# A change to a kernel

A Trainium2 kernel in Tile. Each change is traced through the code before it is run; then its result is given, and at the end why.

## The inputs

From the reference program:

~~~python
D_MODEL = 1024
BATCH = 1
SEQ = 1024
DEPTH = 1
D_MIX = D_MODEL
D_RWKV = D_MIX // 2
D_CONV = D_MIX - D_RWKV
HEAD_DIM = 64
N_RWKV_HEADS = D_RWKV // HEAD_DIM
N_CONV_GROUPS = D_CONV // HEAD_DIM
W_LORA = 32
A_LORA = 32
V_LORA = 32
G_LORA = 96
CONV_WIDTH = 31
FFN_CONV_WIDTH = 3
D_FF = 2816
GLU_COLS = 2 * D_CONV
RWKV_COLS = 3 * D_RWKV + W_LORA + A_LORA + G_LORA
COLS_FIRST = GLU_COLS + RWKV_COLS
COLS_REST = COLS_FIRST + V_LORA
RMS_EPS = 1e-6
LN_EPS = 1e-5
GN_EPS = 64e-5
kernel_name = "rwkv7_conformer_hymba_convffn_trunk"
_drawn_inputs = setup_inputs
def setup_inputs(seed: int = 0) -> dict:
    key = jax.random.key(seed)
    ks = iter(jax.random.split(key, 40))
    f32 = jnp.float32
    def nrm(shape, scale):
        return jax.random.normal(next(ks), shape, f32) * scale
    def unif(shape, lo, hi):
        return jax.random.uniform(next(ks), shape, f32, lo, hi)
    L, Lr = DEPTH, DEPTH - 1
    return {
        "x": nrm((BATCH, SEQ, D_MODEL), 1.0),
        "w_in_first": nrm((D_MODEL, COLS_FIRST), D_MODEL ** -0.5),
        "mu_first": unif((RWKV_COLS,), 0.0, 1.0),
        "w_in_rest": nrm((Lr, D_MODEL, COLS_REST), D_MODEL ** -0.5),
        "mu_rest": unif((Lr, RWKV_COLS + V_LORA), 0.0, 1.0),
        "vres_v0": nrm((Lr, D_RWKV), 0.5),
        "vres_up": nrm((Lr, V_LORA, D_RWKV), 0.1),
        "decay_w0": unif((L, D_RWKV), -6.0, 1.0),
        "decay_up": nrm((L, W_LORA, D_RWKV), 0.1),
        "iclr_a0": nrm((L, D_RWKV), 0.5),
        "iclr_up": nrm((L, A_LORA, D_RWKV), 0.1),
        "gate_up": nrm((L, G_LORA, D_RWKV), G_LORA ** -0.5),
        "k_k": 0.85 + nrm((L, D_RWKV), 0.05),
        "k_a": 1.0 + nrm((L, D_RWKV), 0.05),
        "r_k": nrm((L, N_RWKV_HEADS, HEAD_DIM), 0.1),
        "lnx_g": 1.0 + nrm((L, D_RWKV), 0.05),
        "lnx_b": nrm((L, D_RWKV), 0.01),
        "cconv_w": nrm((L, CONV_WIDTH, D_CONV), CONV_WIDTH ** -0.5),
        "cconv_b": nrm((L, D_CONV), 0.01),
        "cln_g": 1.0 + nrm((L, D_CONV), 0.05),
        "cln_b": nrm((L, D_CONV), 0.01),
        "w_out": nrm((L, D_MIX, D_MODEL), D_MIX ** -0.5),
        "norm_pre_mix": 1.0 + nrm((L, D_MODEL), 0.05),
        "norm_post_mix": 1.0 + nrm((L, D_MODEL), 0.05),
        "norm_pre_ffn": 1.0 + nrm((L, D_MODEL), 0.05),
        "norm_post_ffn": 1.0 + nrm((L, D_MODEL), 0.05),
        "ffn_up": nrm((L, D_MODEL, 2 * D_FF), D_MODEL ** -0.5),
        "ffn_conv_w": nrm((L, FFN_CONV_WIDTH, 2 * D_FF), FFN_CONV_WIDTH ** -0.5),
        "ffn_conv_b": nrm((L, 2 * D_FF), 0.01),
        "ffn_down": nrm((L, D_FF, D_MODEL), D_FF ** -0.5),
    }
def setup_inputs(seed=0):
    import zlib
    import numpy as np
    out = dict(_drawn_inputs(seed))
    spreads = {}
    factors = {'decay_up': 3.732, 'lnx_b': 8.0, 'cconv_b': 4.803, 'cln_b': 8.0, 'ffn_conv_b': 7.022}
    for name, (base, spread) in spreads.items():
        noise = np.random.default_rng([zlib.crc32(name.encode()), seed]).standard_normal(out[name].shape)
        drawn = base * np.exp(spread * noise) if base else spread * noise
        out[name] = __import__('jax').numpy.asarray(drawn.astype(out[name].dtype))
    for name, factor in factors.items():
        out[name] = (out[name] * factor).astype(out[name].dtype)
    return out
~~~

## The kernel

This version passes the check below.

~~~python
import math
from contextlib import ExitStack, contextmanager
from types import SimpleNamespace
import numpy as np
import concourse.bacc as bacc
import concourse.bass as bass
import concourse.mybir as mybir
import concourse.tile as tile
from concourse.bass_utils import run_bass_kernel_spmd
F32 = mybir.dt.float32
F32R = mybir.dt.float32r
BF16 = mybir.dt.bfloat16
AF = mybir.ActivationFunctionType
ALU = mybir.AluOpType
AX = mybir.AxisListType
PSUM = bass.MemoryType.PSUM
DRAM = bass.MemoryType.DRAM
P = 128
SEQ = 1024
D = 1024
KT = D // P
HALF = 512
QUARTER = 256
CH = 64
NCH = QUARTER // CH
NH = 8
D_RWKV = 512
D_CONV = 512
W_LORA = 32
A_LORA = 32
G_LORA = 96
CONV_W = 31
D_FF = 2816
FT = D_FF // P
GLU = 2 * D_CONV
RMS_EPS = 1e-6
LN_EPS = 1e-5
GN_EPS = 64e-5
DECAY = math.exp(-0.5)
POOL_LO = 0
WB = (2, 2, 2)
BUFS = {"rk": 4, "v": 2, "wa": 1, "gd": 1, "pt": 6, "l8": 5, "d": 1, "cb": 5, "r": 3,
        "bvg": 2, "y": 1, "mixr": 1, "co": 6, "c": 4, "cacc": 1, "t2": 2}
PRIO = {"rwkv": 1000, "norm": 200000, "conv": 300000, "proj": 400000}
PARAMS = [
    ("mu_r", 4), ("mu_k", 4), ("mu_v", 4), ("mu_wa", 1), ("mu_g", 1),
    ("k_k", 4), ("k_a", 4), ("r_k", 4), ("lnx_g", 4), ("lnx_b", 4),
    ("w0", 4), ("a0", 4), ("cb", 4), ("cln_g", 4), ("cln_b", 4),
    ("pre_mix", 8), ("pre_ffn", 8), ("cw", 4 * CONV_W),
    ("fw", 3 * 2 * FT), ("fb", 2 * FT),
]
POFF = {}
_o = 0
for _n, _c in PARAMS:
    POFF[_n] = _o
    _o += _c
NPAR = _o
CONSTS = [("ident", 128), ("blk", 128), ("mask", 65), ("scan", 256)]
COFF = {}
_o = 0
for _n, _c in CONSTS:
    COFF[_n] = (_o, _o + _c)
    _o += _c
NCONST = _o
def constants():
    c = np.zeros((P, NCONST), np.float32)
    def put(name, v):
        c[:, COFF[name][0]:COFF[name][1]] = v
    i = np.arange(P)
    put("ident", np.eye(P))
    put("blk", (i[:, None] // 64) == (i[None, :] // 64))
    put("mask", (i[:, None] % CH) <= np.arange(-1, CH)[None, :])
    put("scan", (np.arange(QUARTER) % CH != 0)[None, :])
    return c
class Trunk:
    def __init__(self, ctx, tc, a):
        self.ctx, self.tc, self.nc, self.a = ctx, tc, tc.nc, a
        self.at = dict(PRIO)
        self.n = self.nw = 0
        self.pool_lo = 0
    def nm(self, s):
        self.n += 1
        return f"{s}_{self.n}"
    @contextmanager
    def stream(self, name):
        old, self.tc.cur_priority = self.tc.cur_priority, self.at[name]
        yield
        self.at[name], self.tc.cur_priority = self.tc.cur_priority, old
    def bank(self, tag="pb"):
        return self.psum.tile([P, 512], F32, tag=tag, bufs=self.banks[tag], name=self.nm(tag))
    def tl(self, tag, shape, dt=F32):
        return self.mix.tile(shape, dt, tag=tag, bufs=BUFS[tag], name=self.nm(tag))
    def par(self, name, j, n=P):
        c = POFF[name] + j
        return self.params[:n, c:c + 1]
    def con(self, name):
        return self.const[:, COFF[name][0]:COFF[name][1]]
    def mm(self, out, lhsT, rhs, start=True, stop=True, skip=False):
        return self.nc.tensor.matmul(out, lhsT, rhs, start=start, stop=stop, skip_group_check=skip)
    def after(self, i, first):
        self.tc.add_manual_dep(
            i.ins, first.ins.name,
            mybir.DependencyInfo(mybir.DependencyClass.NoSync, mybir.DependencyReason.DATA),
            reason="the bank's first matmul clears it")
    def transpose(self, out, in_, n=P):
        self.nc.tensor.transpose(out, in_, self.con("ident")[:n, :n])
    def rstd(self, out, ssum, scale, eps, tag="var"):
        n = out.shape[1]
        v = self.small.tile([P, 8], F32, tag=tag, name=self.nm("var"))
        self.nc.vector.tensor_scalar(v[:, :n], ssum, scale, eps, ALU.mult, ALU.add)
        self.nc.gpsimd.tensor_tensor(out, v[:, :n], self.mhalf[:, :n], ALU.pow)
    def split(self, hi, lo, src, pool=False):
        self.nc.scalar.copy(hi, src)
        eng = self.nc.gpsimd if pool else self.nc.vector
        eng.tensor_tensor(lo, src, hi.bitcast(F32), ALU.subtract)
    def weight(self, src, shape):
        with self.tc.high_priority():
            raw = self.wp.tile(shape, F32, tag="wr", bufs=WB[0], name=self.nm("wr"))
            self.nc.sync.dma_start(raw, src)
            hi = self.wp.tile(shape, F32R, tag="wh", bufs=WB[1], name=self.nm("wh"))
            lo = self.wp.tile(shape, F32R, tag="wl", bufs=WB[2], name=self.nm("wl"))
            self.nw += 1
            self.split(hi, lo, raw, self.nw % 4 < self.pool_lo)
        return hi, lo
    def setup(self):
        nc, tc, ctx, a = self.nc, self.tc, self.ctx, self.a
        pool = lambda name, **kw: ctx.enter_context(tc.tile_pool(name=name, bufs=1, **kw))
        self.cp = pool("const")
        self.small = ctx.enter_context(tc.tile_pool(name="small", bufs=6))
        self.wp = ctx.enter_context(tc.tile_pool(name="wp", bufs=1))
        self.hp = ctx.enter_context(tc.tile_pool(name="hp", bufs=2 * KT))
        self.dp = pool("dram", space=DRAM)
        cp = self.cp
        self.params = cp.tile([P, NPAR], F32, name="params")
        nc.sync.dma_start(self.params, a["params"])
        self.const = cp.tile([P, NCONST], F32, name="const")
        nc.sync.dma_start(self.const, a["consts"])
        self.mhalf = cp.tile([P, 8], F32, name="mhalf")
        nc.gpsimd.memset(self.mhalf, -0.5)
        self.mixd = self.dp.tile([SEQ, D], F32, name="mixd")
        self.x1d = self.dp.tile([SEQ, D], F32, name="x1d")
        self.ssq = cp.tile([P, 8, 4], F32, name="ssq")
    def setup_mixer(self, ctx):
        nc, tc, a = self.nc, self.tc, self.a
        pool = lambda name, bufs=1: ctx.enter_context(tc.tile_pool(name=name, bufs=bufs))
        cp = pool("mconst")
        self.mix = pool("mix")
        self.psum = ctx.enter_context(tc.tile_pool(name="psum", bufs=1, space=PSUM))
        self.banks = {"pb": 2, "pn": 1, "pe": 2}
        self.xs = [self.psum.tile([P, 512], F32, name=f"xs{g}") for g in range(2)]
        self.Y = self.psum.tile([P, 512], F32, name="Y")
        self.lora = cp.tile([P, 2, D_RWKV], F32, name="lora")
        nc.sync.dma_start(self.lora, a["lora"])
        n = POFF["k_k"]
        self.omu = cp.tile([P, n], F32, name="omu")
        nc.vector.tensor_scalar(self.omu, self.params[:, :n], -1.0, 1.0, ALU.mult, ALU.add)
        ka = POFF["k_a"]
        self.hw0 = cp.tile([P, 8], F32, name="hw0")
        nc.vector.tensor_scalar(self.hw0, self.params[:, POFF["w0"]:POFF["w0"] + 8], 0.5, None, ALU.mult)
        self.ka = cp.tile([P, 8], F32, name="ka")
        ka = self.params[:, POFF["k_a"]:POFF["k_a"] + 4]
        nc.vector.tensor_scalar(self.ka[:, 0:4], ka, 0.5, None, ALU.mult)
        nc.vector.tensor_scalar(self.ka[:, 4:8], ka, -0.5, 1.0, ALU.mult, ALU.add)
        self.hcw = cp.tile([P, 4 * CONV_W], F32, name="hcw")
        nc.vector.tensor_scalar(self.hcw, self.params[:, POFF["cw"]:POFF["cw"] + 4 * CONV_W], 0.5, None, ALU.mult)
        self.carry = cp.tile([P, n], F32, name="carry")
        self.ccarry = cp.tile([P, 4, CONV_W - 1], F32, name="ccarry")
    def channels(self, rows, gname, hs, toks):
        nc = self.nc
        n = len(rows) * P
        per = 512 // n
        for k0 in range(0, KT, per):
            ps = self.bank("pn")
            for i in range(per):
                k = k0 + i
                for t, row in enumerate(rows):
                    o = (k % 4) * P
                    self.transpose(ps[:, i * n + t * P:i * n + (t + 1) * P], row[k // 4][:, o:o + P])
            for i in range(per):
                g = self.par(gname, k0 + i)
                hi, lo = hs[k0 + i]
                pv = ps[:, i * n:(i + 1) * n]
                nc.scalar.activation(hi[:, toks], pv, AF.Copy, scale=g)
                nc.vector.scalar_tensor_tensor(lo[:, toks], pv, g, hi[:, toks].bitcast(F32), ALU.mult, ALU.subtract)
    def pairs(self, what):
        return [tuple(self.hp.tile([P, HALF], F32R, tag="h", name=self.nm(what)) for _ in range(2))
                for _ in range(KT)]
    def norm_rows(self, h, rows):
        nc = self.nc
        for t, row in enumerate(rows):
            rs = slice(h * HALF + t * P, h * HALF + (t + 1) * P)
            ss = self.small.tile([P, 4], F32, tag="ss", name=self.nm("ss"))
            for j in range(2):
                nc.sync.dma_start(row[j], self.a["x"][rs, j * 512:(j + 1) * 512])
                junk = self.tl("pt", [P, 512])
                nc.scalar.activation(junk, row[j], AF.Square, accum_out=ss[:, j:j + 1])
            nc.vector.tensor_tensor(ss[:, 2:3], ss[:, 0:1], ss[:, 1:2], ALU.add)
            self.rstd(ss[:, 3:4], ss[:, 2:3], 1.0 / D, RMS_EPS)
            for j in range(2):
                nc.scalar.activation(row[j], row[j], AF.Copy, scale=ss[:, 3:4])
    def project(self, src, m, hs):
        ps = self.bank()
        for j in range(2):
            wh, wl = self.weight(src[j], [P, 4, m])
            for kk in range(4):
                hi, lo = hs[4 * j + kk]
                first, last = j == 0 and kk == 0, j == 1 and kk == 3
                self.mm(ps[:m], wh[:, kk], hi, start=first, stop=False)
                self.mm(ps[:m], wh[:, kk], lo, start=False, stop=False)
                self.mm(ps[:m], wl[:, kk], hi, start=False, stop=last)
        return ps
    def shift(self, ps, out, mu, h, n=P):
        nc = self.nc
        m = self.params[:n, mu:mu + 1]
        with self.tc.high_priority():
            nc.scalar.activation(out, ps[:n], AF.Copy, scale=self.omu[:n, mu:mu + 1])
            if h == 1:
                nc.vector.scalar_tensor_tensor(
                    out[:, 0:1], self.carry[:n, mu:mu + 1], m, out[:, 0:1], ALU.mult, ALU.add)
            else:
                nc.vector.tensor_copy(self.carry[:n, mu:mu + 1], ps[:n, HALF - 1:HALF])
            nc.vector.scalar_tensor_tensor(
                out[:, 1:], ps[:n, :HALF - 1], m, out[:, 1:], ALU.mult, ALU.add)
    def wa_in(self, h, hs, st):
        nc = self.nc
        ps = self.project(self.a["w_wa"], 64, hs)
        wa = self.tl("wa", [64, HALF])
        self.shift(ps, wa, POFF["mu_wa"], h, 64)
        nc.scalar.activation(wa[:W_LORA], wa[:W_LORA], AF.Tanh)
        st["wa"] = wa
    def gate_in(self, h, hs, st):
        nc = self.nc
        ps = self.project(self.a["w_g"], G_LORA, hs)
        g = self.tl("gd", [G_LORA, HALF])
        self.shift(ps, g, POFF["mu_g"], h, G_LORA)
        nc.scalar.activation(g, g, AF.Tanh, scale=0.5)
        nc.vector.tensor_scalar(g, g, 0.5, 0.5, ALU.mult, ALU.add)
        st["g"] = g
    def rkv_in(self, h, hs, st, name):
        name, pp = name
        j = "rkv".index(name)
        t = self.tl("v" if name == "v" else "rk", [P, 2, HALF])
        for l in range(2):
            i = 4 * j + 2 * pp + l
            self.shift(self.project(self.a["w_in"][i], P, hs), t[:, l], POFF["mu_r"] + i, h)
        st[name, pp] = t
    def glu_in(self, h, hs, st, i):
        nc, a = self.nc, self.a
        ps2 = self.project(a["w_in"][16 + i], P, hs)
        c = self.tl("c", [P, CONV_W - 1 + HALF])
        with self.tc.high_priority():
            nc.scalar.activation(c[:, CONV_W - 1:], ps2, AF.Tanh, scale=0.5)
        ps1 = self.project(a["w_in"][12 + i], P, hs)
        if h == 0:
            nc.gpsimd.memset(c[:, :CONV_W - 1], 0.0)
        else:
            nc.gpsimd.tensor_copy(c[:, :CONV_W - 1], self.ccarry[:, i])
        with self.tc.high_priority():
            nc.vector.scalar_tensor_tensor(c[:, CONV_W - 1:], c[:, CONV_W - 1:], 1.0, ps1, ALU.add, ALU.mult)
        if h == 0:
            nc.gpsimd.tensor_copy(self.ccarry[:, i], c[:, HALF:])
        st["c", i] = c
    def conv(self, st, i):
        nc = self.nc
        c, co = st["c", i], self.tl("co", [P, HALF])
        st["co", i] = co
        w = lambda j: self.hcw[:, i * CONV_W + j:i * CONV_W + j + 1]
        nc.scalar.activation(co, c[:, :HALF], AF.Identity, scale=w(0), bias=self.par("cb", i))
        for j in range(1, CONV_W):
            nc.vector.scalar_tensor_tensor(co, c[:, j:j + HALF], w(j), co, ALU.mult, ALU.add)
    def conv_norm(self, st):
        nc = self.nc
        co = [st["co", i] for i in range(4)]
        for t in range(4):
            sl = slice(t * P, (t + 1) * P)
            ps = self.bank("pn")
            for i in range(4):
                self.transpose(ps[:, i * P:(i + 1) * P], co[i][:, sl])
            bs = self.small.tile([P, 6], F32, tag="cs", name=self.nm("bs"))
            nc.vector.bn_stats(bs, ps)
            mv = self.small.tile([P, 4], F32, tag="cs", name=self.nm("mv"))
            nc.vector.bn_aggr(mv[:, 0:2], bs)
            self.rstd(mv[:, 2:3], mv[:, 1:2], 1.0, LN_EPS, "cv")
            xn = self.tl("t2", [P, D_CONV])
            nc.vector.tensor_scalar(xn, ps, mv[:, 0:1], mv[:, 2:3], ALU.subtract, ALU.mult)
            ps = self.bank("pn")
            for i in range(4):
                self.transpose(ps[:, i * P:(i + 1) * P], xn[:, i * P:(i + 1) * P])
            for i in range(4):
                nc.scalar.activation(co[i][:, sl], ps[:, i * P:(i + 1) * P], AF.Silu,
                                     bias=self.par("cln_b", i), scale=self.par("cln_g", i))
    def elementwise(self, q, st):
        nc = self.nc
        off = (q % 2) * QUARTER
        tok = slice(off, off + QUARTER)
        w3 = lambda t: t.rearrange("p l (c t) -> p l c t", c=NCH)
        flat = lambda t: t.rearrange("p l t -> p (l t)")
        temp = lambda: self.tl("pt", [P, 2, QUARTER])
        halves = [slice(l * QUARTER, (l + 1) * QUARTER) for l in range(2)]
        w = SimpleNamespace(off=off, st=st, GD=[], bon=[], R=[], CB=[], bv=[])
        w.GE = self.small.tile([P, NCH, NH], F32, tag="GE", bufs=2, name=self.nm("GE"))
        w.AR, w.BK = (self.tl("l8", [P, 4, NCH, 2, CH]) for _ in range(2))
        kks = []
        for pp in range(2):
            k, kk = st["k", pp][:, :, tok], temp()
            ss = self.bank("pe")
            for l in range(2):
                nc.scalar.activation(kk[:, l], k[:, l], AF.Square, scale=self.par("k_k", 2 * pp + l))
            self.mm(ss, self.con("blk"), flat(kk))
            nc.vector.tensor_scalar(flat(kk), ss, 1e-24, None, ALU.max)
            kks.append(kk)
        for kk in kks:
            nc.scalar.activation(kk, kk, AF.Ln)
        for kk in kks:
            nc.scalar.activation(kk, kk, AF.Exp, scale=-0.5)
        for pp in range(2):
            r, k = (st[n, pp][:, :, tok] for n in "rk")
            ar, bk = w.AR[:, 2 * pp:2 * pp + 2], w.BK[:, 2 * pp:2 * pp + 2]
            kk, sg, aa, e = kks[pp], temp(), temp(), temp()
            wf, av = self.bank("pe"), self.bank("pe")
            for l in range(2):
                p = 2 * pp + l
                cs = slice(p * P, (p + 1) * P)
                so = halves[l]
                self.mm(wf[:, so], self.lora[:W_LORA, 0, cs], st["wa"][:W_LORA, tok])
                self.mm(av[:, so], self.lora[W_LORA:64, 0, cs], st["wa"][W_LORA:, tok])
                nc.scalar.activation(sg[:, l], wf[:, so], AF.Tanh, bias=self.hw0[:, p:p + 1], scale=0.5)
                nc.scalar.activation(aa[:, l], av[:, so], AF.Tanh, bias=self.hw0[:, 4 + p:5 + p], scale=0.5)
            nc.vector.tensor_scalar(flat(sg), flat(sg), 1.0, None, ALU.add)
            for l in range(2):
                nc.vector.tensor_tensor_scan(sg[:, l], self.con("scan"), sg[:, l], 0.0, ALU.mult, ALU.add)
                nc.vector.scalar_tensor_tensor(kk[:, l], k[:, l], self.par("k_k", 2 * pp + l), kk[:, l],
                                               ALU.mult, ALU.mult)
            nc.scalar.activation(e, sg, AF.Exp, scale=-0.5 * DECAY)
            nc.scalar.activation(sg, sg, AF.Exp, scale=0.5 * DECAY)
            nc.vector.tensor_tensor(ar[:, :, :, 0, 1:], w3(kk)[:, :, :, 1:], w3(e)[:, :, :, :CH - 1], ALU.mult)
            nc.gpsimd.tensor_copy(ar[:, :, :, 0, 0:1], w3(kk)[:, :, :, 0:1])
            nc.vector.tensor_tensor(ar[:, :, :, 1, :], w3(r), w3(e), ALU.mult)
            gd = self.small.tile([P, 2 * NCH], F32, tag="gd", bufs=4, name=self.nm("gd"))
            last = w3(e)[:, :, :, CH - 1]
            nc.scalar.copy(gd.rearrange("p (l c) -> p l c", l=2), last)
            for hd in range(2):
                nc.scalar.copy(w.GE[64:128, :, 4 * pp + hd:4 * pp + hd + 3:2],
                               last[64 * hd:64 * hd + 64].rearrange("p l c -> p c l"))
            nc.vector.scalar_tensor_tensor(flat(kk), flat(aa), 1.0, flat(kk), ALU.add, ALU.mult)
            nc.vector.scalar_tensor_tensor(bk[:, :, :, 1, :], w3(kk), -0.5, w3(sg), ALU.mult, ALU.mult)
            for l in range(2):
                p = 2 * pp + l
                nc.scalar.activation(aa[:, l], aa[:, l], AF.Identity,
                                     bias=self.ka[:, 4 + p:5 + p], scale=self.ka[:, p:p + 1])
            nc.vector.tensor_tensor(aa, aa, k, ALU.mult)
            nc.vector.tensor_tensor(bk[:, :, :, 0, :], w3(aa), w3(sg), ALU.mult)
            for l in range(2):
                nc.vector.scalar_tensor_tensor(aa[:, l], r[:, l], self.par("r_k", 2 * pp + l), aa[:, l],
                                               ALU.mult, ALU.mult)
            w.GD.append(gd)
            w.bon.append(aa)
        return w
    def scores(self, w, j):
        nc = self.nc
        AR, BK = w.AR, w.BK
        if j == 0:
            w.L = self.tl("l8", [P, NCH * NH, CH])
        Lq = w.L
        mask = lambda o: self.con("mask")[:, o:o + CH].unsqueeze(1).broadcast_to([P, 4, CH])
        for c in (2 * j, 2 * j + 1):
            CB = self.tl("cb", [P, NH, 2, CH])
            w.CB.append(CB)
            for hd in range(2):
                hp = slice(64 * hd, 64 * hd + 64)
                ps = self.bank("pe")
                for p in range(4):
                    self.mm(ps[:, p * P:(p + 1) * P], BK[hp, p, c].rearrange("p a t -> p (a t)"),
                            AR[hp, p, c].rearrange("p a t -> p (a t)"))
                pv = ps.rearrange("p (u a t) -> p u a t", u=4, a=2)
                us = slice(c * NH + hd, (c + 1) * NH, 2)
                nc.vector.tensor_tensor(Lq[:, us], pv[:, :, 0], mask(0), ALU.mult)
                nc.vector.tensor_tensor(CB[:, hd::2, 0], pv[:, :, 1], mask(1), ALU.mult)
    def keys(self, w):
        nc = self.nc
        for pp in range(2):
            bv = w.BK[:, 2 * pp:2 * pp + 2].rearrange("p l c a t -> p (l c) (a t)")
            ge = w.GD[pp].unsqueeze(2).broadcast_to([P, 2 * NCH, 2 * CH])
            nc.vector.tensor_tensor(bv, bv, ge, ALU.mult)
        for c in range(NCH):
            ps = self.bank("pe")
            for p in range(4):
                self.transpose(ps[:, p * P:(p + 1) * P], w.BK[:, p, c].rearrange("p a t -> p (a t)"))
            nc.scalar.copy(w.CB[c][:, :, 1], ps.rearrange("p (h t) -> p h t", h=NH))
    def bonus(self, w):
        nc = self.nc
        st, off = w.st, w.off
        for j in range(2):
            bo = self.bank("pe")
            b = self.tl("bvg", [P, 4, P])
            for pp in range(2):
                self.mm(bo[:, pp * 256:(pp + 1) * 256], self.con("blk"), w.bon[pp][:, :, j * P:(j + 1) * P])
            for pp in range(2):
                nc.vector.tensor_tensor(b[:, 2 * pp:2 * pp + 2],
                                        bo[:, pp * 256:(pp + 1) * 256].rearrange("p (l t) -> p l t", l=2),
                                        st["v", pp][:, :, off + j * P:off + (j + 1) * P], ALU.mult)
            w.bv.append(b)
    def inverses(self, w):
        nc = self.nc
        Lq = w.L
        w.D = Dq = self.tl("d", [P, 32, 32])
        for b in range(2):
            s = slice(64 + 32 * b, 96 + 32 * b)
            w.mark = nc.vector.transpose(Dq[s], Lq[s, :, 32 * b:32 * b + 32].rearrange("p u t -> p t u"))
        dv = Dq[64:128]
        nc.gpsimd.memset(dv.rearrange("p i j -> p (i j)")[:, ::33], 1.0)
        for j in range(1, 31):
            n = 31 - j
            tmp = self.small.tile([P, 256], F32, tag="sub", bufs=1, name=self.nm("sub"))
            tv = tmp[64:128, :n * j].rearrange("p (i c) -> p i c", i=n)
            nc.gpsimd.tensor_tensor(tv, dv[:, j + 1:, j:j + 1].broadcast_to([64, n, j]),
                                    dv[:, j:j + 1, :j].broadcast_to([64, n, j]), ALU.mult)
            nc.gpsimd.tensor_tensor(dv[:, j + 1:, :j], dv[:, j + 1:, :j], tv, ALU.add)
    def merge(self, w):
        nc = self.nc
        Lq, Dq = w.L, w.D
        w.RT = RT = self.tl("l8", [P, NCH * NH, CH])
        nc.gpsimd.memset(RT[32:64, :, 0:32], 0.0)
        for b in range(2):
            s = slice(64 + 32 * b, 96 + 32 * b)
            o = slice(32 * b, 32 * b + 32)
            nc.vector.transpose(RT[o, :, o].rearrange("p u i -> p i u"), Dq[s])
        nc.vector.transpose(RT[64:96, :, 0:32].rearrange("p u j -> p j u"), Dq[64:96].rearrange("p i j -> p j i"))
        for hf in range(2):
            ps = self.bank("pe")
            for u in range(16):
                g = 16 * hf + u
                self.mm(ps[32:64, u * 32:(u + 1) * 32], Lq[64:96, g, 32:64], RT[64:96, g, 0:32])
            nc.scalar.copy(Dq[32:64, 16 * hf:16 * hf + 16], ps[32:64].rearrange("p (u t) -> p u t", u=16))
            ps = self.bank("pe")
            for u in range(16):
                g = 16 * hf + u
                self.mm(ps[0:32, u * 32:(u + 1) * 32], Dq[32:64, g], RT[32:64, g, 32:64])
            nc.scalar.copy(RT[0:32, 16 * hf:16 * hf + 16, 32:64], ps[0:32].rearrange("p (u t) -> p u t", u=16))
        lv = Lq.rearrange("p (c q d) t -> p d q c t", c=NCH, q=4)
        rv = RT.rearrange("p (c q d) t -> p d q c t", c=NCH, q=4)
        for hd in range(2):
            hp = slice(64 * hd, 64 * hd + 64)
            for l in range(2):
                ls = slice(2 * l, 2 * l + 2)
                nc.scalar.copy(lv[64:128, hd, ls], w.AR[hp, ls, :, 0])
                nc.scalar.copy(rv[64:128, hd, ls], w.AR[hp, ls, :, 1])
    def values(self, w, c):
        R = w.R[c]
        ps = self.bank("pe")
        for p in range(4):
            self.transpose(ps[0:64, p * P:(p + 1) * P],
                           w.st["v", p // 2][:, p % 2, w.off + c * CH:w.off + (c + 1) * CH])
        self.nc.scalar.copy(R[0:64], ps[0:64].rearrange("p (h t) -> p h t", h=NH))
    def recurrence(self, w, c, mixr, last):
        nc = self.nc
        Lq, RT, R, CB, Y = w.L, w.RT, w.R[c], w.CB[c], self.Y
        yr = slice(64 * (c % 2), 64 * (c % 2) + 64)
        heads = lambda t: t.rearrange("p (h t) -> p h t", t=CH)
        if not last:
            nxt = self.tl("r", [P, NH, CH])
            if c == NCH - 1:
                self.R = nxt
            else:
                w.R.append(nxt)
        first = None
        for g in range(2):
            hs = range(4 * g, 4 * g + 4)
            gs = slice(4 * g, 4 * g + 4)
            xs = self.xs[g]
            o = lambda h, b=0: slice(b + (h % 4) * CH, b + (h % 4 + 1) * CH)
            for h in hs:
                self.mm(xs[0:64, o(h)], Lq[:, c * NH + h], R[:, h])
            for h in hs:
                i = self.mm(Y[yr, h * CH:(h + 1) * CH], RT[64:128, c * NH + h], R[64:128, h],
                            start=first is None, stop=False, skip=True)
                if first is None:
                    first = i
                else:
                    self.after(i, first)
            XG = self.small.tile([P, 4, CH], F32, tag="XG", bufs=2, name=self.nm("XG"))
            nc.scalar.copy(XG[0:64], heads(xs[0:64, 0:256]))
            if not last:
                nc.gpsimd.tensor_tensor(XG[64:128], R[64:128, gs],
                                        w.GE[64:128, c, gs].unsqueeze(2).broadcast_to([64, 4, CH]), ALU.mult)
            for h in hs:
                self.mm(xs[64:128, o(h)], RT[0:64, c * NH + h], XG[0:64, h % 4])
            nc.scalar.copy(R[64:128, gs], heads(xs[64:128, 0:256]))
            if not last:
                for h in hs:
                    self.mm(xs[64:128, o(h, 256)], CB[:, h, 1], R[:, h])
                nc.vector.tensor_tensor(nxt[64:128, gs], heads(xs[64:128, 256:512]), XG[64:128], ALU.add)
            for h in hs:
                self.mm(Y[yr, h * CH:(h + 1) * CH], CB[:, h, 0], R[:, h], start=False, stop=True, skip=True)
        if c % 2 == 0:
            return
        j = c // 2
        y = self.tl("y", [P, NH, CH])
        nc.scalar.copy(y, heads(Y))
        y2 = self.bank("pe")
        s = self.small.tile([P, 3, NH], F32, tag="gn", name=self.nm("gn"), bufs=3)
        bc = lambda t: t.unsqueeze(2).broadcast_to([P, NH, CH])
        nc.vector.tensor_reduce(s[:, 0], y, AX.X, ALU.add)
        nc.vector.tensor_scalar(s[:, 0], s[:, 0], -1.0 / CH, None, ALU.mult)
        nc.vector.tensor_tensor(y, y, bc(s[:, 0]), ALU.add)
        nc.scalar.activation(heads(y2), y, AF.Square)
        nc.vector.tensor_reduce(s[:, 1], heads(y2), AX.X, ALU.add)
        self.rstd(s[:, 2], s[:, 1], 1.0 / CH, GN_EPS, "gv")
        nc.vector.tensor_tensor(y, y, bc(s[:, 2]), ALU.mult)
        ps, gp = self.bank("pe"), self.bank("pe")
        yv = y.rearrange("p h t -> p (h t)")
        ts = slice(w.off + j * P, w.off + (j + 1) * P)
        for p in range(4):
            o = slice(p * P, (p + 1) * P)
            self.transpose(ps[:, o], yv[:, o])
        for p in range(4):
            o = slice(p * P, (p + 1) * P)
            self.mm(gp[:, o], self.lora[:G_LORA, 1, o], w.st["g"][:, ts])
        ms = mixr[:, :, ts]
        for p in range(4):
            nc.scalar.activation(ms[:, p], ps[:, p * P:(p + 1) * P], AF.Identity,
                                 bias=self.par("lnx_b", p), scale=self.par("lnx_g", p))
        nc.vector.tensor_tensor(ms, ms, w.bv[j], ALU.add)
        nc.vector.tensor_tensor(ms, ms, gp.rearrange("p (a t) -> p a t", a=4), ALU.mult)
    def rows_project(self, acts, src, nk, tags, evac):
        for ch in range(2):
            pss = [self.bank(t) for t in tags]
            for k in range(nk):
                wh, wl = self.weight(src[ch, k], [P, 512])
                hi, lo = acts[k]
                for t in range(4):
                    s = slice(t * P, (t + 1) * P)
                    self.mm(pss[t], hi[:, s], wh, start=k == 0, stop=False)
                    self.mm(pss[t], hi[:, s], wl, start=False, stop=False)
                    self.mm(pss[t], lo[:, s], wh, start=False, stop=k == nk - 1)
            for t in range(4):
                evac(t, ch, pss[t])
    def w_out(self, h, mixr, co):
        nc = self.nc
        if h == 0:
            acts = self.pairs("m")
        else:
            acts = []
            for tags in (("l8", "l8"), ("l8", "l8")):
                two = [self.tl(n, [P, 4, HALF], F32R) for n in tags]
                acts += [tuple(b[:, k] for b in two) for k in range(4)]
        for k in range(KT):
            self.split(*acts[k], mixr[:, k] if k < 4 else co[k - 4])
        def evac(ch, pss):
            for b, ps in enumerate(pss):
                o = self.tl("t2", [P, 512])
                with self.tc.high_priority():
                    nc.vector.tensor_copy(o, ps)
                    for t in range(2):
                        tt = 4 * h + 2 * b + t
                        c = slice(t * 256, (t + 1) * 256)
                        nc.scalar.activation(ps[:, c], ps[:, c], AF.Square, accum_out=self.ssq[:, tt, ch:ch + 1])
                r = h * HALF + b * 256
                nc.sync.dma_start(
                    self.mixd[r:r + 256, ch * 256:(ch + 1) * 256].rearrange("(t p) c -> p t c", t=2),
                    o.rearrange("p (t c) -> p t c", t=2))
        for ch in range(4):
            pss = [self.bank(), self.bank()]
            first = [None, None]
            for k2 in range(KT // 2):
                wh, wl = self.weight(self.a["w_out"][ch, k2], [P, 2, 256])
                for kk in range(2):
                    k = 2 * k2 + kk
                    hi, lo = acts[k]
                    for t in range(4):
                        s = slice(t * P, (t + 1) * P)
                        out = pss[t // 2][:, (t % 2) * 256:(t % 2 + 1) * 256]
                        start = k == 0 and t % 2 == 0
                        i = self.mm(out, hi[:, s], wh[:, kk], start=start, stop=False, skip=True)
                        if start:
                            first = i
                        elif k == 0:
                            self.after(i, first)
                        self.mm(out, hi[:, s], wl[:, kk], start=False, stop=False, skip=True)
                        self.mm(out, lo[:, s], wh[:, kk], start=False, stop=k == KT - 1, skip=True)
            evac(ch, pss)
    def setup_ffn(self, ctx):
        nc, tc = self.nc, self.tc
        pool = lambda name, bufs=1: ctx.enter_context(tc.tile_pool(name=name, bufs=bufs))
        cp = pool("fconst")
        self.psum = ctx.enter_context(tc.tile_pool(name="psum2", bufs=1, space=PSUM))
        self.banks = {"pb": 6, "pn": 2}
        self.rowp = pool("rowp")
        self.ap = pool("actp", 2 * FT)
        self.hbp = pool("hbp", 4)
        self.f2p = pool("f2p", 5)
        self.post_mix, self.post_ffn = (cp.tile([P, D], F32, name=n) for n in ("post_mix", "post_ffn"))
        nc.sync.dma_start(self.post_mix, self.a["post_mix"].broadcast_to([P, D]))
        nc.sync.dma_start(self.post_ffn, self.a["post_ffn"].broadcast_to([P, D]))
        self.fcarry = cp.tile([P, 2 * FT, 2], F32, name="fcarry")
        self.fss = cp.tile([P, 8, 2], F32, name="fss")
    def row(self, tag, n):
        return self.rowp.tile([P, D], F32, tag=tag, bufs=n, name=self.nm(tag))
    def norm_ffn(self, h, row, post):
        nc = self.nc
        hs = self.pairs("f")
        for tp in range(2):
            rows = []
            for t in range(2):
                tt = 4 * h + 2 * tp + t
                rs = slice(tt * P, (tt + 1) * P)
                m, x = row(), row()
                nc.sync.dma_start(m, self.mixd[rs])
                nc.sync.dma_start(x, self.a["x"][rs])
                s = self.small.tile([P, 4], F32, tag="ss", name=self.nm("ss"))
                nc.vector.tensor_reduce(s[:, 0:1], self.ssq[:, tt], AX.X, ALU.add)
                self.rstd(s[:, 1:2], s[:, 0:1], 1.0 / D, RMS_EPS)
                nc.vector.scalar_tensor_tensor(m, m, s[:, 1:2], post, ALU.mult, ALU.mult)
                nc.vector.tensor_tensor(x, x, m, ALU.add)
                nc.sync.dma_start(self.x1d[rs], x)
                nc.scalar.activation(m, x, AF.Square, accum_out=s[:, 2:3])
                self.rstd(s[:, 3:4], s[:, 2:3], 1.0 / D, RMS_EPS)
                nc.scalar.activation(m, x, AF.Copy, scale=s[:, 3:4])
                rows.append((m[:, :512], m[:, 512:]))
            self.channels(rows, "pre_ffn", hs, slice(tp * 256, (tp + 1) * 256))
        return hs
    def ffn_up(self, h, hs):
        nc, a = self.nc, self.a
        acts = []
        for i in range(FT):
            accs = []
            for br in range(2):
                ch = br * FT + i
                ps = self.project(a["ffn_up"][ch], P, hs)
                hb = self.hbp.tile([P, 2 + HALF], F32, tag="hb", name=self.nm("hb"))
                with self.tc.high_priority():
                    nc.scalar.copy(hb[:, 2:], ps)
                if h == 0:
                    nc.gpsimd.memset(hb[:, :2], 0.0)
                    nc.gpsimd.tensor_copy(self.fcarry[:, ch], hb[:, HALF:])
                else:
                    nc.gpsimd.tensor_copy(hb[:, :2], self.fcarry[:, ch])
                acc = self.f2p.tile([P, HALF], F32, tag="f2", name=self.nm("acc"))
                w = lambda j: self.par("fw", j * 2 * FT + ch)
                if br == 0:
                    nc.vector.tensor_scalar(acc, hb[:, :HALF], w(0), self.par("fb", ch), ALU.mult, ALU.add)
                    for j in (1, 2):
                        nc.vector.scalar_tensor_tensor(acc, hb[:, j:j + HALF], w(j), acc, ALU.mult, ALU.add)
                else:
                    tmp = self.f2p.tile([P, HALF], F32, tag="f2", name=self.nm("tmp"))
                    nc.gpsimd.tensor_scalar(acc, hb[:, :HALF], w(0), self.par("fb", ch), ALU.mult, ALU.add)
                    for j in (1, 2):
                        nc.gpsimd.tensor_scalar(tmp, hb[:, j:j + HALF], w(j), None, ALU.mult)
                        nc.gpsimd.tensor_tensor(acc, acc, tmp, ALU.add)
                accs.append(acc)
            nc.scalar.activation(accs[0], accs[0], AF.Gelu_apprx_tanh)
            nc.vector.tensor_tensor(accs[0], accs[0], accs[1], ALU.mult)
            hi = self.ap.tile([P, HALF], F32R, tag="act", name=self.nm("ahi"))
            lo = self.ap.tile([P, HALF], F32R, tag="act", name=self.nm("alo"))
            self.split(hi, lo, accs[0])
            acts.append((hi, lo))
        return acts
    def ffn_down(self, h, acts):
        nc = self.nc
        rows = [None] * 4
        def evac(t, ch, ps):
            tt = 4 * h + t
            rs = slice(tt * P, (tt + 1) * P)
            if ch == 0:
                rows[t] = self.row("row", 5)
            f = rows[t]
            cs = slice(ch * 512, (ch + 1) * 512)
            with self.tc.high_priority():
                nc.vector.tensor_copy(f[:, cs], ps)
                nc.scalar.activation(ps, ps, AF.Square, accum_out=self.fss[:, tt, ch:ch + 1])
            if ch == 0:
                return
            s = self.small.tile([P, 2], F32, tag="ss", name=self.nm("ss"))
            nc.vector.tensor_tensor(s[:, 0:1], self.fss[:, tt, 0:1], self.fss[:, tt, 1:2], ALU.add)
            self.rstd(s[:, 1:2], s[:, 0:1], 1.0 / D, RMS_EPS)
            x = self.row("row", 5)
            nc.sync.dma_start(x, self.x1d[rs])
            nc.vector.scalar_tensor_tensor(f, f, s[:, 1:2], self.post_ffn, ALU.mult, ALU.mult)
            nc.vector.tensor_tensor(x, x, f, ALU.add)
            nc.sync.dma_start(self.a["out"][rs], x)
        self.rows_project(acts, self.a["ffn_down"], FT, ("pb",) * 4, evac)
    def run(self):
        self.setup()
        sts = [{}, {}]
        with ExitStack() as ctx:
            self.setup_mixer(ctx)
            self.pool_lo = POOL_LO
            h0 = self.mixer(sts)
            self.pool_lo = 0
        with ExitStack() as ctx:
            self.setup_ffn(ctx)
            acts = self.ffn_up(0, h0)
            h1 = self.norm_ffn(1, lambda: self.row("nrow", 4), self.post_mix)
            self.ffn_down(0, acts)
            acts = self.ffn_up(1, h1)
            self.ffn_down(1, acts)
    def mixer(self, sts):
        nc = self.nc
        W = [None] * 4
        mixes = [None] * 2
        def project(h, hs, names):
            with self.stream("proj"):
                for n in names.split():
                    if n == "w":
                        self.wa_in(h, hs, sts[h])
                    elif n == "g":
                        self.gate_in(h, hs, sts[h])
                    elif n[0] == "u":
                        self.glu_in(h, hs, sts[h], int(n[1]))
                    else:
                        self.rkv_in(h, hs, sts[h], (n[0], int(n[1])))
        def elementwise(q):
            with self.stream("rwkv"):
                W[q] = self.elementwise(q, sts[q // 2])
        def chunk(q, c):
            with self.stream("rwkv"):
                if c == 0:
                    W[q].R.append(self.R)
                self.values(W[q], c)
                self.recurrence(W[q], c, mixes[q // 2], q == 3 and c == NCH - 1)
        def step(fn, q, *args):
            if q < 4:
                with self.stream("rwkv"):
                    fn(W[q], *args)
        def prepare(q, chain=True):
            if q:
                chunk(q - 1, 0)
            if q < 4:
                elementwise(q)
            if q:
                chunk(q - 1, 1)
            step(self.scores, q, 0)
            if q:
                chunk(q - 1, 2)
            step(self.scores, q, 1)
            step(self.inverses, q)
            step(self.keys, q)
            if q:
                chunk(q - 1, 3)
            step(self.merge, q)
        def conv(h, tiles, q):
            with self.stream("conv"), self.tc.issue_after(W[q].mark.ins):
                for i in tiles:
                    self.conv(sts[h], i)
        def conv_norm(h):
            with self.stream("conv"):
                self.conv_norm(sts[h])
        def channels(rows, hs):
            with self.stream("norm"):
                self.channels(rows, "pre_mix", hs, slice(0, HALF))
        cut = lambda t: (t[:, :512], t[:, 512:])
        with self.stream("norm"):
            two = [self.tl("l8", [P, 2, D]) for _ in range(2)]
            rows = [cut(two[t // 2][:, t % 2]) for t in range(4)]
            self.norm_rows(0, rows)
        hs = self.pairs("h")
        channels(rows, hs)
        self.R = self.tl("r", [P, NH, CH])
        nc.vector.memset(self.R[64:128], 0.0)
        project(0, hs, "k0 k1 w r0 r1")
        with self.stream("norm"):
            two = self.tl("mixr", [P, 2, D])
            rows = [cut(two[:, t]) for t in range(2)]
            rows += [cut(self.tl("cb", [P, D])), tuple(self.tl("co", [P, 512]) for _ in range(2))]
            self.norm_rows(1, rows)
        prepare(0)
        project(0, hs, "v0 v1 g u0 u1")
        conv(0, (0, 1), 0)
        project(0, hs, "u2 u3")
        hs = self.pairs("h")
        channels(rows, hs)
        step(self.bonus, 0)
        mixes[0] = self.tl("mixr", [P, 4, HALF])
        prepare(1)
        conv(0, (2, 3), 1)
        conv_norm(0)
        project(1, hs, "k0 u0 k1 u1 r0 u2 r1 u3 w")
        step(self.bonus, 1)
        prepare(2)
        conv(1, (0, 1), 2)
        project(1, hs, "v0 v1 g")
        step(self.bonus, 2)
        with self.stream("proj"):
            self.w_out(0, mixes[0], [sts[0]["co", i] for i in range(4)])
        mixes[1] = self.tl("mixr", [P, 4, HALF])
        prepare(3)
        conv(1, (2, 3), 3)
        conv_norm(1)
        step(self.bonus, 3)
        with self.stream("norm"):
            post = self.tl("v", [P, D])
            nc.sync.dma_start(post, self.a["post_mix"].broadcast_to([P, D]))
            h0 = self.norm_ffn(0, lambda: self.tl("rk", [P, D]), post)
        prepare(4)
        with self.stream("proj"):
            self.w_out(1, mixes[1], [sts[1]["co", i] for i in range(4)])
        return h0
def pack(ins):
    f = lambda n: np.asarray(ins[n], np.float32)
    out = {}
    out["x"] = f("x").reshape(SEQ, D)
    w = f("w_in_first")
    def kmajor(cols):
        m = cols.shape[1]
        return np.ascontiguousarray(cols.reshape(2, 4, P, m).transpose(0, 2, 1, 3))
    q0 = GLU
    starts = [q0 + i * P for i in range(12)] + [i * P for i in range(8)]
    out["w_in"] = np.stack([kmajor(w[:, s:s + P]) for s in starts])
    o3 = q0 + 3 * D_RWKV
    out["w_wa"] = kmajor(w[:, o3:o3 + W_LORA + A_LORA])
    out["w_g"] = kmajor(w[:, o3 + W_LORA + A_LORA:])
    lora = np.zeros((P, 2, D_RWKV), np.float32)
    lora[:W_LORA, 0] = f("decay_up")[0]
    lora[W_LORA:W_LORA + A_LORA, 0] = f("iclr_up")[0]
    lora[:G_LORA, 1] = f("gate_up")[0]
    out["lora"] = lora
    def rows(m, nk):
        return np.ascontiguousarray(m.reshape(nk, P, 2, 512).transpose(2, 0, 1, 3))
    out["w_out"] = np.ascontiguousarray(
        f("w_out")[0].reshape(KT // 2, 2, P, 4, 256).transpose(3, 0, 2, 1, 4))
    out["ffn_down"] = rows(f("ffn_down")[0], FT)
    up = f("ffn_up")[0]
    out["ffn_up"] = np.ascontiguousarray(up.reshape(2, 4, P, 2 * FT, P).transpose(3, 0, 2, 1, 4))
    mu = f("mu_first")
    def pad(v):
        r = np.zeros(P, np.float32)
        r[:v.size] = v
        return r
    o = 3 * D_RWKV
    vals = {
        "mu_r": mu[:512], "mu_k": mu[512:1024], "mu_v": mu[1024:1536],
        "mu_wa": pad(mu[o:o + 64]), "mu_g": pad(mu[o + 64:]),
        "k_k": f("k_k")[0], "k_a": f("k_a")[0], "r_k": f("r_k")[0].reshape(-1),
        "lnx_g": f("lnx_g")[0], "lnx_b": f("lnx_b")[0], "w0": f("decay_w0")[0], "a0": f("iclr_a0")[0],
        "cb": f("cconv_b")[0], "cln_g": f("cln_g")[0], "cln_b": f("cln_b")[0],
        "pre_mix": f("norm_pre_mix")[0], "pre_ffn": f("norm_pre_ffn")[0],
        "cw": f("cconv_w")[0].reshape(CONV_W, 4, P).transpose(1, 0, 2).reshape(-1),
        "fw": f("ffn_conv_w")[0].reshape(-1), "fb": f("ffn_conv_b")[0],
    }
    out["params"] = np.ascontiguousarray(
        np.concatenate([vals[n].reshape(c, P) for n, c in PARAMS]).T)
    out["consts"] = constants()
    out["post_mix"] = f("norm_post_mix")
    out["post_ffn"] = f("norm_post_ffn")
    return out
def build(nc, arrays):
    a = {n: nc.dram_tensor(n, v.shape, F32, kind="ExternalInput").ap() for n, v in arrays.items()}
    a["out"] = nc.dram_tensor("out", (SEQ, D), F32, kind="ExternalOutput").ap()
    with tile.TileContext(nc, schedule_with_timeline_sim=True) as tc, ExitStack() as ctx:
        Trunk(ctx, tc, a).run()
def kernel(**inputs):
    arrays = pack(inputs)
    nc = bacc.Bacc("TRN2", target_bir_lowering=False, num_devices=1)
    build(nc, arrays)
    res = run_bass_kernel_spmd(nc, [arrays], core_ids=[0])
    return np.asarray(res.results[0]["out"]).reshape(np.shape(inputs["x"]))
~~~

## The check

Each version is built for the chip and then run in the instruction-level simulator with its race detector on. The run must end, and the outputs must be finite and agree with the reference within bounds. A version can fail by a data race, a semaphore race, a deadlock, NaN or inf, wrong values, a read of memory that it has not written, or a refusal by the build. The simulator fills memory that was never written with NaN and refuses most reads of bytes that still belong to an earlier tile. Tile gives a tile its slot at its first write; tiles of one tag take their slots in the order in which the code first writes them, while other ready work may be reordered; a deadlock over slots is found when the kernel is built.

## Change 1, to the kernel above

~~~diff
--- before.py
+++ after.py
@@ -38,8 +38,8 @@
 GN_EPS = 64e-5
 DECAY = math.exp(-0.5)
 POOL_LO = 0
-WB = (2, 2, 2)
-BUFS = {"rk": 4, "v": 2, "wa": 1, "gd": 1, "pt": 6, "l8": 5, "d": 1, "cb": 5, "r": 3,
+WB = (1, 1, 1)
+BUFS = {"rk": 4, "v": 2, "wa": 1, "gd": 1, "pt": 7, "l8": 5, "d": 1, "cb": 6, "r": 3,
         "bvg": 2, "y": 1, "mixr": 1, "co": 6, "c": 4, "cacc": 1, "t2": 2}
 PRIO = {"rwkv": 1000, "norm": 200000, "conv": 300000, "proj": 400000}
 PARAMS = [
@@ -126,7 +126,7 @@
         nc, tc, ctx, a = self.nc, self.tc, self.ctx, self.a
         pool = lambda name, **kw: ctx.enter_context(tc.tile_pool(name=name, bufs=1, **kw))
         self.cp = pool("const")
-        self.small = ctx.enter_context(tc.tile_pool(name="small", bufs=6))
+        self.small = ctx.enter_context(tc.tile_pool(name="small", bufs=4))
         self.wp = ctx.enter_context(tc.tile_pool(name="wp", bufs=1))
         self.hp = ctx.enter_context(tc.tile_pool(name="hp", bufs=2 * KT))
         self.dp = pool("dram", space=DRAM)
@@ -161,8 +161,8 @@
         ka = self.params[:, POFF["k_a"]:POFF["k_a"] + 4]
         nc.vector.tensor_scalar(self.ka[:, 0:4], ka, 0.5, None, ALU.mult)
         nc.vector.tensor_scalar(self.ka[:, 4:8], ka, -0.5, 1.0, ALU.mult, ALU.add)
-        self.hcw = cp.tile([P, 4 * CONV_W], F32, name="hcw")
-        nc.vector.tensor_scalar(self.hcw, self.params[:, POFF["cw"]:POFF["cw"] + 4 * CONV_W], 0.5, None, ALU.mult)
+        cw = self.params[:, POFF["cw"]:POFF["cw"] + 4 * CONV_W]
+        nc.vector.tensor_scalar(cw, cw, 0.5, None, ALU.mult)
         self.carry = cp.tile([P, n], F32, name="carry")
         self.ccarry = cp.tile([P, 4, CONV_W - 1], F32, name="ccarry")
     def channels(self, rows, gname, hs, toks):
@@ -264,7 +264,7 @@
         nc = self.nc
         c, co = st["c", i], self.tl("co", [P, HALF])
         st["co", i] = co
-        w = lambda j: self.hcw[:, i * CONV_W + j:i * CONV_W + j + 1]
+        w = lambda j: self.par("cw", i * CONV_W + j)
         nc.scalar.activation(co, c[:, :HALF], AF.Identity, scale=w(0), bias=self.par("cb", i))
         for j in range(1, CONV_W):
             nc.vector.scalar_tensor_tensor(co, c[:, j:j + HALF], w(j), co, ALU.mult, ALU.add)
@@ -722,22 +722,18 @@
             if q < 4:
                 with self.stream("rwkv"):
                     fn(W[q], *args)
-        def prepare(q, chain=True):
+        def prepare(q):
             if q:
                 chunk(q - 1, 0)
-            if q < 4:
-                elementwise(q)
+            step(self.scores, q, 0)
             if q:
                 chunk(q - 1, 1)
-            step(self.scores, q, 0)
-            if q:
-                chunk(q - 1, 2)
             step(self.scores, q, 1)
             step(self.inverses, q)
             step(self.keys, q)
             if q:
+                chunk(q - 1, 2)
                 chunk(q - 1, 3)
-            step(self.merge, q)
         def conv(h, tiles, q):
             with self.stream("conv"), self.tc.issue_after(W[q].mark.ins):
                 for i in tiles:
@@ -763,6 +759,7 @@
             rows = [cut(two[:, t]) for t in range(2)]
             rows += [cut(self.tl("cb", [P, D])), tuple(self.tl("co", [P, 512]) for _ in range(2))]
             self.norm_rows(1, rows)
+        elementwise(0)
         prepare(0)
         project(0, hs, "v0 v1 g u0 u1")
         conv(0, (0, 1), 0)
@@ -770,14 +767,20 @@
         hs = self.pairs("h")
         channels(rows, hs)
         step(self.bonus, 0)
+        step(self.merge, 0)
+        elementwise(1)
         mixes[0] = self.tl("mixr", [P, 4, HALF])
         prepare(1)
         conv(0, (2, 3), 1)
         conv_norm(0)
-        project(1, hs, "k0 u0 k1 u1 r0 u2 r1 u3 w")
         step(self.bonus, 1)
+        step(self.merge, 1)
+        project(1, hs, "k0 k1 w u0 r0 u1 r1 u2 u3")
+        elementwise(2)
         prepare(2)
         conv(1, (0, 1), 2)
+        elementwise(3)
+        step(self.merge, 2)
         project(1, hs, "v0 v1 g")
         step(self.bonus, 2)
         with self.stream("proj"):
@@ -787,6 +790,7 @@
         conv(1, (2, 3), 3)
         conv_norm(1)
         step(self.bonus, 3)
+        step(self.merge, 3)
         with self.stream("norm"):
             post = self.tl("v", [P, D])
             nc.sync.dma_start(post, self.a["post_mix"].broadcast_to([P, D]))
~~~

### Trace

1. The diff, in order.
- `WB = (1, 1, 1)`: tags wr, wh and wl drop to one slot each.
- `BUFS`: pt 6 to 7, cb 5 to 6.
- Pool `small`: 6 to 4 buffers, for tags without their own `bufs`.
- `hcw` is removed; the cw columns of `params` are halved in place.
- `conv`: `w(j)` reads `self.par("cw", ...)`.
- `prepare`: `elementwise` and `merge` leave, and chunks 1 to 3 move.
- `mixer`: `elementwise(0..3)` and `merge` 0..3 get explicit places, and half 1's projection order changes.

2. Weights with one slot. `project` calls `weight` for j=0, runs 12 matmuls on wh/wl, then calls it for j=1. Does anything keep the j=0 pair past j=1's first write? No: `self.mm(ps[:m], wl[:, kk], hi, ...)` at kk=3 is the last reader. In `w_out` the pair for k2 ends at kk=1, t=3, and in `rows_project` it ends at t=3. The tile `raw` ends at `split`. All loads follow program order within the tags, so for its slots every next load waits only on the earlier `split` and earlier matmuls. This costs time only.

3. `small` with 4. Tag ss: `norm_rows` ends each ss with its row's `AF.Copy`, and `norm_ffn` holds two. Tag cs: `bs` and `mv`, two per t, each ended within its own t. Tags var, cv and gv are read by the `ALU.pow` straight after. GE, gd, XG, gn and sub carry their own `bufs`. No tile needs a fifth of its tag.

4. The cw halving. Is anyone else reading cw, or reading it before the halving? The only reader is `conv`, through `par`, whose column `POFF["cw"] + i*31 + j` is the old hcw index plus `POFF["cw"]`. The producer is the params DMA in `setup`, then `tensor_scalar(cw, cw, 0.5, ...)`, traced before every conv. It runs once, because `setup_mixer` is called once. Same-address elementwise work is in place with no offset, and Tile tracks the read after write. The FFN reads fw and fb, which are other columns. The values stay 0.5*w.

5. Space: wr, wh and wl lose 3 x 2048 = 6144 bytes. pt gains 2048 and cb gains 4096, together 6144. hcw and the small buffers shrink further. The total does not grow, and the FFN phase only shrinks.

6. Definitions before use. `elementwise(0)` follows "k0 k1 w r0 r1". `elementwise(1)` uses the same half. `elementwise(2)` follows "k0 k1 w u0 r0 u1 r1 u2 u3", so k, r and wa of half 1 exist, as they do for `elementwise(3)`. merge(q) is traced before chunk(q,0) for all q: 0 before `prepare(1)`, 1 before `prepare(2)`, 2 before `prepare(3)`, 3 before `prepare(4)`. `bonus(2)` follows "v0 v1 g". `W[q].mark` is set by `inverses` inside `prepare(q)` before each `conv(..., q)`. In `prepare(4)`, `step` skips scores, inverses and keys. `scores` precedes `keys`, so BK is still unscaled there, and L rows 64:128 reach `inverses` before `merge` overwrites them.

7. l8, five slots, in first-write order. a, b, AR0, BK0 and L0 fill five. RT0 and AR1 take a and b, freed by `channels`. BK1 takes BK0's slot, since keys(0) is past. L1 in scores(1,0) takes AR0's, whose last reader is merge(0). Live: L0, RT0, AR1, BK1, L1. chunk(0,3) frees L0 and RT0. RT1, AR2 and BK2 need three slots: L0, RT0 and BK1 give them. L2 takes AR1's.

8. The last l8 trips. After `prepare(2)`, chunk(1,3) has freed L1 and RT1, and keys(2) has freed BK2. Does the early `elementwise(3)` starve merge(2)? AR3, BK3 and RT2 need three, and exactly those three are free; AR2 and L2 make five. L3 takes AR2's after merge(2). RT3 follows chunk(2,3). The four tiles of `w_out(1)` come after chunk(3,3) in code, and all five slots can be free then. No cycle arises.

9. pt, seven slots. `elementwise(3)` now precedes `bonus(2)`, so the two aa tiles of q=2 stay live. Then kk0, kk1, sg, aa and e of pp=0 make 7. For pp=1, kk0, sg and e are freed by pp=0's own instructions (`bk[...,1,:]`, `bk[...,0,:]`, `ar[...,1,:]`, the gd and GE copies). Live becomes bon, bon, aa0, kk1, sg1, aa1, e1: 7 again. With six slots this would block; seven is exact. For q=0, 1 and 2 the previous bonus comes earlier, so fewer are live.

10. cb, six slots. The row tile and CB0's four make five. After chunk(0,0), scores(1,0) writes two: CB0 1..3, two new and perhaps the rows tile, six. scores(1,1) follows chunk(0,1): CB0 2..3 and four of CB1 are six, with the rows tile needed back. Could its release depend on scores(1,1)? It is read by the half 1 `channels`, which needs only hp slots from project(0) and bank pn, all traced earlier. For q=2 and 3, chunks (q-1,0) and (q-1,1) free two before the same point: six again.

11. Other tags. d: D(q) ends in merge(q), traced before inverses(q+1). GE, two: GE3 needs GE1, last read in chunk(1,3), inside `prepare(2)`. Small gd, four: two per quarter, ended by keys(q). bvg, two: bonus(q+1) follows chunk(q,3). rk and wa: half 0 ends at `elementwise(1)`. v: half 1 is written after chunk(1,3) and bonus(1). Mix gd: g of half 0 ends in chunk(1,3), earlier than project(1, "v0 v1 g"). c: u0..u3 of half 1 follow all four convs of half 0. `post` on tag v waits for the `values` of q=3 in `prepare(4)`, which need nothing from the norm stream: recurrence uses pe, gv, gn and XG, not ss, var, pn or hp. `w_out(1)` needs pb, l8, t2, wr, wh and wl, also clear of it.

12. The recurrence. self.R is passed on by chunk(q-1,3) before chunk(q,0) appends it, since `prepare` still runs chunks 0, 1, 2, 3 in order. CB[:, h, 1] comes from keys(q), before any chunk(q, .). mixr: mixes[0] is first written in chunk(0,1), after `channels` freed the rows; mixes[1] in chunk(2,1), after `w_out(0)` is traced.

13. PSUM: pb 2, pn 1, pe 2, xs 2 and Y 1 are still eight banks. Within `elementwise`, wf and av hold both pe banks and need no third. The moved blocks keep their pe tiles internal, so nothing is held across them. Y keeps its `after` edges. Tile orders engines that share a bank.

14. Weighing. No read without a writer, no changed value and no growth in space was found. The riskiest change is `elementwise(3)` before `bonus(2)`. It is closed by `"pt": 7` together with the releases within pp=0, and for l8 by keys(2) and chunk(1,3) standing before it. The remaining doubt is a slot-order cycle in the scheduler on the exact counts of pt, l8 and cb. The forecast is a pass.

Verdict before the run: it passes the check (chance of passing: 87 in 100).

### Result

The version passed the check.

## Why change 1 passed

A near version deadlocked:

~~~text
DeadlockException: Deadlock detected!
Tile l8_458_2401 (needed by I-2402, InstMemset from kernel.py::423) is waiting for a slot of tag 'l8' of pool 'mix' (bufs=5); all of that tag's slots are held by l8_151_741, l8_327_1591, l8_333_1677, l8_334_1678, l8_356_1823.
Tile cb_376_1955 (needed by I-1962, InstTensorTensor from kernel.py::378) is waiting for a slot of tag 'cb' of pool 'mix' (bufs=5); all of that tag's slots are held by cb_158_772, cb_161_787, cb_357_1824, cb_360_1839, cb_373_1940.
Tile pe_410_2066 (needed by I-2067, InstMatmult from kernel.py::106) is waiting for a slot of tag 'pe' of pool 'psum' (bufs=2); all of that tag's slots are held by pe_377_1956, pe_378_1963.
[cut]
~~~

From that version to this one:

~~~diff
--- before.py
+++ after.py
@@ -39,6 +39,6 @@
 DECAY = math.exp(-0.5)
 POOL_LO = 0
-WB = (2, 2, 2)
-BUFS = {"rk": 4, "v": 2, "wa": 1, "gd": 1, "pt": 7, "l8": 5, "d": 1, "cb": 5, "r": 3,
+WB = (1, 1, 1)
+BUFS = {"rk": 4, "v": 2, "wa": 1, "gd": 1, "pt": 7, "l8": 5, "d": 1, "cb": 6, "r": 3,
         "bvg": 2, "y": 1, "mixr": 1, "co": 6, "c": 4, "cacc": 1, "t2": 2}
 PRIO = {"rwkv": 1000, "norm": 200000, "conv": 300000, "proj": 400000}
~~~

The easiest place to break is tag cb in `prepare(1)`. `scores` writes one 4096-byte CB per chunk and `recurrence` is its last reader. `step(self.scores, q, 1)` now stands before `chunk(q - 1, 2)`. After `chunk(0, 0)` and `chunk(0, 1)`, two CBs of q=0 are still live while all four of q=1 are written: 2 + 4 = 6. `"cb": 6` holds exactly that.

The near version has `"cb": 5`. Its message shows cb_376_1955 waiting behind cb_158_772 and cb_161_787 (likely chunks 2 and 3 of q=0) and three newer tiles, likely the first three of q=1. The waiting tile would be the sixth. Its evacuation holds pe_377_1956 and pe_378_1963, so pe_410_2066 (likely the first bank of `keys(1)`) cannot start. `chunk(0, 2)`, which would free a CB, needs a pe bank behind it. l8_458_2401, likely RT of `merge(1)`, waits in turn for a slot: L0 and RT0 are released by `chunk(0, 3)`, and BK1 by `keys(1)`.

The passing kernel before the change survived on five because `chunk(q - 1, 2)` ran before `scores(q, 1)`: 1 + 4 = 5. The rule, that a tile waits at its first write in code order within its tag, is stated with the check. `WB = (1, 1, 1)` frees 3 x 2048 = 6144 bytes, covering cb's extra 4096; whether the near version's WB would fit with six cb slots is not run.

On a chip. No chip run of this version is shown, and a pass in the simulator leaves that open.

The trace in hindsight. The forecast was right. Step 10 decided it: "CB0 2..3 and four of CB1 are six", the count that five slots failed in the near run. Step 7's live set, L0, RT0, AR1, BK1 and L1, fits the five l8 holders in the message.

Step 3 is false in "`norm_ffn` holds two": each `s` has its last read in `nc.scalar.activation(m, x, AF.Copy, scale=s[:, 3:4])` of its own row, so one is needed in code order. Step 1 is also false in "chunks 1 to 3 move": within `prepare` only `chunk(q - 1, 1)` and `chunk(q - 1, 2)` move against the steps that stay, while `chunk(q - 1, 3)` still follows `keys`.

Step 14 ranked `elementwise(3)` and `"pt": 7` as riskiest. The near version already had pt at 7. Two settings separate the two runs, `WB` and the cb count. `WB` only takes slots away, so it cannot have removed the deadlock, and the cb count that step 10 closed did. The pass settles the doubt about a slot cycle on pt, l8 and cb for this build.

To carry over. When blocks that write tiles of a tag are moved ahead of the blocks that last read older tiles of it, recount that tag's live tiles at each first write in code order and compare with its `bufs`.
